# A change to a kernel

A Trainium2 kernel in Tile. Each change is traced through the code before it is run; then its result is given, and at the end why.

## The inputs

From the reference program:

~~~python
D_MODEL = 1024
BATCH = 1
SEQ = 1024
DEPTH = 2
N_MIXERS = 2
N_META = 16
POOL_WINDOWS = (2, 4, 8, 16)
N_POOL_GROUPS = len(POOL_WINDOWS)
POOL_GC = D_MODEL // N_POOL_GROUPS
HEAD_DIM = 64
N_HEADS = D_MODEL // (2 * HEAD_DIM)
V_DIM = 2 * HEAD_DIM
Q_BLOCK = 128
N_BUCKETS = 32
MAX_DISTANCE = 128
D_FF = ((8 * D_MODEL + 3 * 256 - 1) // (3 * 256)) * 256
N_POOL_LAYERS = (DEPTH + 1) // 2
N_ATTN_LAYERS = DEPTH // 2
RMS_EPS = 1e-6
NEG_INF = -1e30
kernel_name = "hybrid_pool_diffattn_swiglu"
_drawn_inputs = setup_inputs
def setup_inputs(seed: int = 0) -> dict:
    key = jax.random.key(seed)
    ks = jax.random.split(key, 20)
    f32 = jnp.float32
    nrm = lambda k, s, sc: jax.random.normal(k, s, f32) * sc
    D, F = D_MODEL, D_FF
    return {
        "x": nrm(ks[0], (BATCH, SEQ, D), 1.0),
        "meta_tokens": nrm(ks[1], (N_META, D), 1.0),
        "rel_bias": nrm(ks[2], (N_BUCKETS, N_HEADS), 0.5),
        "mix_norm_g": 1.0 + nrm(ks[3], (DEPTH, D), 0.05),
        "ffn_norm_g": 1.0 + nrm(ks[4], (DEPTH, D), 0.05),
        "pool_w": nrm(ks[5], (N_POOL_LAYERS, N_POOL_GROUPS, POOL_GC, POOL_GC), POOL_GC ** -0.5),
        "pool_scale": 1.0 + nrm(ks[6], (N_POOL_LAYERS, D), 0.1),
        "attn_w_qkv": nrm(ks[7], (N_ATTN_LAYERS, D, 3 * D), D ** -0.5),
        "attn_w_o": nrm(ks[8], (N_ATTN_LAYERS, D, D), D ** -0.5),
        "lambda_q1": nrm(ks[9], (N_ATTN_LAYERS, HEAD_DIM), 0.1),
        "lambda_k1": nrm(ks[10], (N_ATTN_LAYERS, HEAD_DIM), 0.1),
        "lambda_q2": nrm(ks[11], (N_ATTN_LAYERS, HEAD_DIM), 0.1),
        "lambda_k2": nrm(ks[12], (N_ATTN_LAYERS, HEAD_DIM), 0.1),
        "subln_g": 1.0 + nrm(ks[13], (N_ATTN_LAYERS, V_DIM), 0.05),
        "ffn_w_gate": nrm(ks[14], (DEPTH, D, F), D ** -0.5),
        "ffn_w_up": nrm(ks[15], (DEPTH, D, F), D ** -0.5),
        "ffn_w_down": nrm(ks[16], (DEPTH, F, D), F ** -0.5),
        "final_norm_g": 1.0 + nrm(ks[17], (D,), 0.05),
    }
def setup_inputs(seed=0):
    import zlib
    import numpy as np
    out = dict(_drawn_inputs(seed))
    spreads = {}
    factors = {}
    for name, (base, spread) in spreads.items():
        noise = np.random.default_rng([zlib.crc32(name.encode()), seed]).standard_normal(out[name].shape)
        drawn = base * np.exp(spread * noise) if base else spread * noise
        out[name] = __import__('jax').numpy.asarray(drawn.astype(out[name].dtype))
    for name, factor in factors.items():
        out[name] = (out[name] * factor).astype(out[name].dtype)
    return out
~~~

## The kernel

This version passes the check below. Parts that the changes do not touch are left out, as marked.

~~~python
import math
from contextlib import ExitStack, nullcontext
import numpy as np
import concourse.bass as bass
import concourse.tile as tile
from concourse import mybir
F32 = mybir.dt.float32
F32R = mybir.dt.float32r
AF = mybir.ActivationFunctionType
ALU = mybir.AluOpType
AX = mybir.AxisListType
P = 128
D = 1024
KT = D // P
N_META = 16
SEQ = 1024
L = SEQ + N_META
# ... lines 18 to 20 left out
HD = 64
WC = (348, 348, 344)
C0 = (0, 348, 696)
NCH = 3
WMAX = 348
# ... lines 26 to 32 left out
FINLAG = (0, 14, 7)
LASTPOOL = 3
PAIRS = {1: 0, 3: 2, 5: 4, 7: 6}
OUTS = ({0: 0, 2: 1, 4: 3, 6: 5, 7: 7}, PAIRS, PAIRS)
JOB = 6
NPRE = 3
EARLY = 4
HALF = 512
OFF1 = {1: 0, 2: 512, 0: 768}
W1 = {1: 512, 2: 256, 0: 256}
NT = 6
NRING = 5
PLAN = [1, 0, 1, 2, 1, 0, 2, 13]
PLANB = [4, 3, 2, 6, 0, 3, 2, 1]
PLAN6 = [1, 5, 1, 2, 1, 13, 1, 1]
PLAN6B = [3, 2, 0, 4, 0, 0, 3, 3]
PLAN7 = [3, 4, 1, 1, 0, 2, 10, 0]
PLAN7B = [8, 1, 4, 7, 0, 9, 1, 3]
KB = 116
NKB = 9
NBUCK = 32
MAXDIST = 128
EPS = 1e-6
NEG = -1e30
LAMBDA_INIT = 0.8 - 0.6 * math.exp(-0.3 * 1)
BW = 240
NU = BW + P - 1
VCOLS = {"mix0": 0, "ffn0": 8, "mix1": 16, "ffn1": 24, "fin": 32, "pscale": 40, "subg": 48}
PACE = {1: (1, 0.75, 1, 1, 0.7), 2: (4, 1, 1, 1.5, 0.7)}
ORD = {getattr(mybir.EngineType, n) for n in ("PE","Activation","DVE","Pool",)}
def kblocks(n):
    return [(b, min(KB, L - b * KB)) for b in range(-(-n // KB))]
def drain(*gens):
    gens = list(gens)
    while gens:
        for g in list(gens):
            if next(g, gens) is gens:
                gens.remove(g)
def fill(gen, n):
    for _ in range(n):
        next(gen, None)
def weave(main, side):
    debt = 0.0
    for lead in side:
        debt += lead or 0.0
        while debt >= 1.0:
            next(main, None)
            debt -= 1.0
def seq(*gens):
    for g in gens:
        yield from g
class Trunk:
    def __init__(self, ctx, tc, ap):
        self.ctx, self.tc, self.nc, self.ap = ctx, tc, tc.nc, ap
        nc = self.nc
        self.const = ctx.enter_context(tc.tile_pool(name="const", bufs=1))
        self.xnp = ctx.enter_context(tc.tile_pool(name="xnp", bufs=6))
# ... lines 90 to 96 stand in the diff
        c = self.const
        self.ident = c.tile([P, P], F32, name="ident")
        self.ones = c.tile([P, P], F32, name="ones")
        self.vec = c.tile([P, 49], F32, name="vec")
        self.eps = c.tile([P, 1], F32, name="eps")
        self.flip = c.tile([P, P], F32, name="flip")
        nc.vector.memset(self.ones, 1.0)
        nc.vector.memset(self.eps, EPS)
        self.hs = None
        self.pre = {0: {"w": {}}}
    def gcol(self, nm, k):
        o = VCOLS[nm] + k
        return self.vec[:, o : o + 1]
    def psb(self, nm):
        return self.psB.tile([P, 512], F32, tag="b", name=nm)
    def psa(self, nm):
        return self.psA.tile([P, 2, 512], F32, tag="a", name=nm)
    def slot(self, i, dt, nm):
        return self.keep.tile([P, 3 * WMAX], dt, tag=f"d{i}", name=nm)
    def small(self, dt, nm):
        return self.keep.tile([P, WMAX], dt, tag="ah", bufs=7, name=nm)
    def fetch_w(self, src, pool, nm, tag, raw=None):
        if raw is None:
            raw = self.wp.tile([P, D], F32, tag="raw", bufs=2, name=f"raw_{nm}")
        self.nc.sync.dma_start(raw, src)
        return raw, pool, nm, tag
    def split_w(self, raw, pool, nm, tag, eng=None, pieces=1):
        nc = self.nc
        eng = eng or nc.vector
        if pool is self.keep:
            wh, wl = (self.slot(2 * self.nd + i, F32R, f"{nm}_{s}")[:, :D] for i, s in enumerate("hl"))
            self.nd = (self.nd + 1) % 4
        else:
            wh = pool.tile([P, D], F32R, tag=f"{tag}h", name=f"{nm}_h")
            wl = pool.tile([P, D], F32R, tag=f"{tag}l", name=f"{nm}_l")
        nc.scalar.copy(wh, raw)
        step = D // pieces
        for o in range(0, D, step):
            sl = slice(o, o + step)
            eng.tensor_tensor(wl[:, sl], raw[:, sl], wh[:, sl].bitcast(F32), op=ALU.subtract)
        return wh, wl
    def load_w(self, src, pool, nm, tag, eng=None, pieces=1):
        return self.split_w(*self.fetch_w(src, pool, nm, tag), eng, pieces)
    def mm3(self, out, w, x, first, last, skip=False):
        nc = self.nc
        wh, wl = w
        xh, xl = x
        nc.tensor.matmul(out, wh, xh, start=first, stop=False, skip_group_check=skip)
        nc.tensor.matmul(out, wh, xl, start=False, stop=False, skip_group_check=skip)
        nc.tensor.matmul(out, wl, xh, start=False, stop=last, skip_group_check=skip)
# ... lines 147 to 153 stand in the diff
        late = []
        for k in range(KT):
            if ys:
                next(ys)
# ... lines 158 to 167 stand in the diff
                terms.append(sq)
            elif k:
                eng = nc.vector if (ys and k > LASTPOOL) or (w > WMAX and k % 2) else nc.gpsimd
                def add(eng=eng, acc=acc, x=(acc if n else prev), sq=sq):
                    eng.tensor_tensor(acc[:, :w], x[:, :w], sq[:, :w], op=ALU.add)
                if ys and eng is nc.vector:
                    late.append(add)
                else:
                    add()
                n = 1
            else:
                n = 0
            prev = sq
        for _ in range(lag):
            yield
        if ys:
# ... lines 184 to 190 stand in the diff
    def rstd_tail(self, out, terms, w, nm, wide=False, ps=None):
        nc = self.nc
        acc = terms[0]
        if wide:
            pair = self.psa(f"msr_{nm}")
# ... lines 196 to 209 stand in the diff
                src = st[:n, 2, c0:c1]
                nc.vector.tensor_reduce(src, ps[:n, : nt * ncol].rearrange("p (i j) -> p j i", j=ncol)[:, c0:c1, :], op=ALU.add, axis=AX.X)
            nc.scalar.activation(st[:n, 0, c0:c1], src, AF.Sqrt, bias=self.eps[:n], scale=1.0 / D)
            nc.vector.reciprocal(st[:n, 1, c0:c1], st[:n, 0, c0:c1])
        yield
# ... lines 215 to 220 stand in the diff
        out = {}
        drain(self.rstd_gen(out, h, a, b, nm, lag))
        return out[nm]
    def norm_gen(self, out, h, c, a, b, g, nm, lag=9, npool=3, acc=None, wide=False, ps=None):
        nc = self.nc
        w = b - a
        o = {}
        yield from self.rstd_gen(o, h, a, b, nm, lag, wide) if acc is None else self.rstd_tail(o, acc, w, nm, wide, ps)
        r = o[nm]
        yield
        xh = self.xnp.tile([P, KT, XW], F32R, tag="xx", name=f"xh_{nm}")
        xl = self.xnp.tile([P, KT, XW], F32R, tag="xx", name=f"xl_{nm}")
        for k in range(KT):
            t = self.tp.tile([P, WMAX], F32, tag="xt", bufs=3, name=f"xt_{nm}_{k}")
            nc.vector.scalar_tensor_tensor(t[:, :w], h[:, k, a:b], self.gcol(g, k), r[:, :w], op0=ALU.mult, op1=ALU.mult)
            nc.scalar.copy(xh[:, k, a:b], t[:, :w])
            eng = nc.gpsimd if (k % 2 == 1 and k // 2 < npool) else nc.vector
            eng.tensor_tensor(xl[:, k, a:b], t[:, :w], xh[:, k, a:b].bitcast(F32), op=ALU.subtract)
            yield
        out[c] = (xh, xl)
    def norm_split(self, h, c, a, b, g, nm, lag=9, npool=3):
        out = {}
        drain(self.norm_gen(out, h, c, a, b, g, nm, lag, npool))
        return out[c]
    def new_h(self, nm, cs=range(NCH)):
        pools = (self.keep, self.keep, self.hp2)
        return [pools[c].tile([P, KT, WMAX], F32, tag=f"h{c}", name=f"h{c}_{nm}") for c in cs]
    def open_ffn_pools(self, ctx):
        tc = self.tc
        self.fp = ctx.enter_context(tc.tile_pool(name="fp", bufs=7, reuse_waits="tile"))
        self.tp = ctx.enter_context(tc.tile_pool(name="tp", bufs=2, reuse_waits="tile"))
        self.hp2 = ctx.enter_context(tc.tile_pool(name="hp2", bufs=1, reuse_waits="tile"))
    def band_setup(self, mx, raw):
        nc = self.nc
        zero = self.tp.tile([P, WMAX], F32, tag="xt", bufs=3, name="zero")[:, :ZPAD]
        self.bt = mx.tile([P, ZPAD + 4 * (BANDW + ZPAD)], F32R, name="bt")
        self.bdl = mx.tile([P, 4, HALO], F32R, name="bdl")
        nc.vector.memset(zero, 0.0)
        nc.vector.tensor_copy(self.bt[:, :ZPAD], zero)
        body = self.bt[:, ZPAD:].rearrange("p (g n) -> p g n", g=4)
        for g in range(4):
            nc.vector.tensor_copy(body[:, g, BANDW:], zero)
        for j in range(2):
            g = slice(2 * j, 2 * j + 2)
            nc.vector.tensor_copy(body[:, g, :BANDW], raw[j][:, : 2 * BANDW].rearrange("p (g n) -> p g n", g=2))
        self.bt0 = []
        for g in range(4):
            d = raw[g // 2][:, 2 * BANDW + (g % 2) * HALO : 2 * BANDW + (g % 2) * HALO + HALO]
            nm = f"bt0_{g}"
            t = self.fp.tile([P, WMAX], F32R, tag="al", name=nm) if g % 2 else self.small(F32R, nm)
            nc.gpsimd.tensor_copy(t[:, HALO:256], body[:, g, HALO:256].bitcast(F32))
            nc.gpsimd.tensor_copy(t[:, :HALO], d)
            nc.gpsimd.tensor_tensor(self.bdl[:, g, :], d, t[:, :HALO].bitcast(F32), op=ALU.subtract)
            self.bt0.append(t)
    def tok_tile(self, c):
        n = WC[c] + (HALO if c else 0)
        return self.xnp.tile([P, 3, D], F32, tag="xx", name=f"tr_{c}"), [min(P, n - P * j) for j in range(3)]
    def tok_load(self, c, tok, order=(0, 1, 2)):
        nc, ap = self.nc, self.ap
        lead = HALO if c else 0
        xl, rows = tok
        for j in order:
            r = rows[j]
            t0 = C0[c] - lead + P * j
            nc.sync.dma_start(xl[:r, j, :], ap["xtok"][t0 : t0 + r])
        return xl, rows
    def tok_tools(self, c, raw, rows):
# ... lines 288 to 290 left out
        st = [self.tp.tile([P, 3], F32, tag="tst", bufs=6, name=f"tst_{c}_{j}") for j in range(3)]
        def stat(j):
            r = rows[j]
# ... lines 294 to 296 left out
        def hi(j, eng):
            r = rows[j]
# ... lines 299 to 302 left out
            else:
                eng.tensor_scalar(xh[:r, j, :], src, rs, None, op0=ALU.mult)
        def lo(j):
            r = rows[j]
            nc.vector.scalar_tensor_tensor(xl[:r, j, :], raw[:r, j, :], st[j][:r, 2:3], xh[:r, j, :].bitcast(F32), op0=ALU.mult, op1=ALU.subtract)
        return xh, xl, stat, hi, lo
    def pool_mm(self, c, ps, k, t, j, start, stop):
        xh, xl, rows = t
# ... lines 311 to 314 left out
        r = rows[j]
# ... lines 316 to 321 left out
        xh, xl, _ = t
        g, fs = k // 2, slice(k * P, k * P + P)
        self.nc.tensor.matmul(ps[:, :HALO], xh[:, 0, fs], self.bdl[:, g, :], start=False, stop=False)
    def pool_split(self, c, ps, ks, pp):
        nc = self.nc
        w = WC[c]
        for k in ks:
            ph = self.small(F32R, f"ph_{c}_{k}")
            nc.scalar.activation(ph[:, :w], ps[k][:, :w], AF.Copy, scale=self.gcol("mix0", k))
            pl = self.fp.tile([P, WMAX], F32R, tag="al", name=f"pl_{c}_{k}")
            pp[k] = ph[:, :w], pl[:, :w]
        for k in ks:
            ph, pl = pp[k]
            nc.vector.scalar_tensor_tensor(pl, ps[k][:, :w], self.gcol("mix0", k), ph.bitcast(F32), op0=ALU.mult, op1=ALU.subtract)
    def pool_out(self, c, m, pp, pw):
# ... lines 337 to 343 left out
        self.nc.vector.scalar_tensor_tensor(h[:, m, :w], ps[:, :w], self.gcol("pscale", m), h[:, m, :w], op0=ALU.mult, op1=ALU.add)
    def start(self, mx, tok, raw_band, pw, pre, nxt, load_rest):
# ... lines 346 to 348 left out
        rows = tok[1]
        xh, xl, stat, hi, lo = self.tok_tools(0, *tok)
        t = (xh, xl, rows)
# ... lines 352 to 354 left out
        for _ in range(NWARM):
# ... lines 356 to 381 left out
        acc = self.tp.tile([P, WMAX], F32, tag="acc", bufs=3, name="acc_f00")
        terms = [acc]
# ... lines 384 to 389 left out
        def square(g):
            for m in (2 * g, 2 * g + 1):
                sq = sqs[m] = self.tp.tile([P, WMAX], F32, tag="sq", bufs=4, name=f"sq_f00_{m}")
                nc.scalar.activation(sq[:, :w], h[:, m, :w], AF.Square)
                if m > NPRE:
                    if m % 2:
                        nc.vector.tensor_tensor(sq[:, :w], sqs[m - 1][:, :w], sq[:, :w], op=ALU.add)
                        terms.append(sq)
                elif m:
                    nc.gpsimd.tensor_tensor(acc[:, :w], (acc if m > 1 else sqs[0])[:, :w], sq[:, :w], op=ALU.add)
# ... lines 400 to 406 left out
        def norm():
            ng.append(self.norm_gen(out, h, 0, 0, w, "ffn0", "f00", acc=terms, ps=ms[0]))
            next(ng[0])
# ... lines 410 to 415 left out
        steps = {
# ... lines 417 to 425 left out
            "n": norm, "r": lambda: next(ng[0]), "x": load_rest,
        }
        for nm in START.split():
            steps[nm]()
        ng = ng[0]
        drain(ng)
# ... lines 432 to 435 left out
    def mix_gen(self, c, tok, pw, terms, lead, rate, given):
        nc = self.nc
        acc = terms[0]
# ... lines 439 to 452 left out
        def square(g):
            for m in (2 * g, 2 * g + 1):
                sq = self.tp.tile([P, WMAX], F32, tag="sq", bufs=4, name=f"sq_f0{c}_{m}")
                nc.scalar.activation(sq[:, :w], h[:, m, :w], AF.Square)
                if m > 5:
                    terms.append(sq)
                elif m:
                    nc.gpsimd.tensor_tensor(acc[:, :w], (acc if m > 1 else pp["sq"])[:, :w], sq[:, :w], op=ALU.add)
                pp["sq"] = sq
# ... lines 462 to 473 left out
    def ffn(self, l, xn, rng, done, head=None, hook=None, tailhook=None, nf=2, pre=None, begin=None, cs=range(NCH)):
# ... lines 475 to 477 left out
        def phase_a(f, c, g, u, by_k=False):
# ... lines 479 to 488 left out
            st = self.tp.tile([P, WMAX], F32, tag="silu", bufs=3, name=f"s_{l}_{f}_{c}")
            nc.scalar.activation(st[:, :w], ps[:, 0, :w], AF.Silu)
            at = st
            nc.vector.tensor_tensor(at[:, :w], ps[:, 1, :w], st[:, :w], op=ALU.mult)
            ah = self.small(F32R, f"ah_{l}_{f}_{c}")
            al = self.fp.tile([P, WMAX], F32R, tag="al", name=f"al_{l}_{f}_{c}")
# ... lines 495 to 515 left out
        for j, fs in enumerate(chunks):
# ... lines 517 to 522 left out
            if first:
# ... lines 524 to 528 left out
                if True:
                    for n, c in enumerate(cs):
                        main = seq(*[phase_a(f, c, *ws[f], True) for f in fs], phase_b(j, fs, c))
                        if head and n + 1 < NCH:
                            weave(main, head(n + 1))
                        drain(main)
                if hook:
                    hook()
            elif j == 1:
                self.nd = 0
                tw = self.twist0(xn)
                run = seq(*[phase_a(f, c, *ws[f]) for c in (1, 0, 2) for f in fs])
                while not next(tw):
                    fill(run, 3)
                while not next(tw):
                    fill(run, 2)
                drain(run)
            elif last:
                drain(self.down0(j - 1, acts), tw)
                for f in fs:
                    load_d(f)
                aa = [seq(*[phase_a(f, c, *ws[f]) for f in fs]) for c in cs]
                drain(seq(aa[0], aa[1], phase_b(j, fs, cs[0])))
                drain(phase_b(j, fs, cs[1], range(HOLD)), done(cs[0]))
                drain(aa[2])
                drain(phase_b(j, fs, cs[1], range(HOLD, KT)))
                tailhook()
                drain(phase_b(j, fs, cs[2]), done(cs[1]))
                drain(done(cs[2]))
            else:
                sg = {}
                drain(self.gate0(j, xn, sg))
                drain(self.down0(j - 1, acts))
                drain(self.up0(j, xn, sg, acts))
# ... lines 563 to 568 left out
    def unit0(self, src, nm):
        t = self.ring0(nm)
        hi, lo = t[:, :HALF], t[:, HALF:]
# ... lines 572 to 577 left out
    def t0(self, nm):
        tags = ("silu", "sq", "acc", "xt", "sq", "silu", "acc", "xt", "sq", "silu", "acc", "xt", "sq")
        self.nt0 = getattr(self, "nt0", -1) + 1
        tag = tags[self.nt0 % len(tags)]
        return self.tp.tile([P, WMAX], F32, tag=tag, bufs=4 if tag == "sq" else 3, name=nm)
    def twist0(self, xn):
        V = self.nc.vector
        rows = [self.slot(i, F32R, f"tw_{i}") for i in range(8)]
        def row(i):
            return rows[i // 3][:, i % 3 * WMAX : i % 3 * WMAX + WMAX]
        T = self.T0 = {(n, hl, k): row((n - 1) * 8 + hl * 4 + k) for n in (1, 2, 3) for hl in range(2) for k in range(4)}
        for k in range(4):
            for hl in range(2):
                T[4, hl, k] = xn[1][hl][:, k, :WMAX]
        def part(j, i, k):
            return [xn[j][hl][:, 4 * i + k, :WMAX].bitcast(F32) for hl in range(2)]
        def pair(n, k):
            return [T[n, hl, k] for hl in range(2)]
        def diff(nm, a, b, op=ALU.subtract):
# ... lines 597 to 627 left out
    def wino0(self, p, nm, src, xn, use):
        nc, ap = self.nc, self.ap
        V, G = nc.vector, nc.gpsimd
        held = {}
# ... lines 632 to 639 left out
        A = {(i + 1, k + 1): raw[i][:, k * HALF : k * HALF + HALF] for i in range(2) for k in range(2)}
        w2 = WC[2]
        xw = self.psa(f"xw_{nm}0_{p}")
        X, W = (xw[:, i, :WMAX] for i in range(2))
# ... lines 644 to 663 left out
        Y = bank("y0")[:, :WMAX]
# ... lines 665 to 681 left out
        Z = bank("z0")[:, :WMAX]
# ... lines 683 to 689 left out
    def gate0(self, p, xn, s):
# ... lines 691 to 697 left out
        yield from self.wino0(p, "g", "gate", xn, use)
    def up0(self, p, xn, s, acts):
        nc = self.nc
        def use(i, j, t):
            d = s.pop((i, j)) if j == 2 else t
            nc.vector.tensor_tensor(d, t, d if j == 2 else s.pop((i, j)), op=ALU.mult)
            ah = self.small(F32R, f"ah0_{p}_{i}_{j}")[:, : WC[j]]
            al = self.fp.tile([P, WMAX], F32R, tag="al", name=f"al0_{p}_{i}_{j}")[:, : WC[j]]
            self.split(d, ah, al)
            acts[2 * p + i, j] = (ah, al)
        yield from self.wino0(p, "u", "up", xn, use)
    def down0(self, p, acts):
# ... lines 710 to 712 left out
        for q in range(2):
            u = [self.unit0(raw[i][:, q * HALF : q * HALF + HALF], f"d0_{p}_{q}{i}") for i in range(2)]
# ... lines 715 to 724 left out
    def setup_bias(self):
# ... lines 726 to 730 left out
        with tc.tile_pool(name="su", bufs=1) as su:
# ... lines 732 to 744 left out
            pr = su.tile([P, 2, HD], F32, name="pr")
            nc.vector.tensor_tensor(pr[:, 0, :], lv[:, 0, :], lv[:, 1, :], op=ALU.mult)
            nc.vector.tensor_tensor(pr[:, 1, :], lv[:, 2, :], lv[:, 3, :], op=ALU.mult)
            sm = su.tile([P, 2], F32, name="sm")
            nc.vector.tensor_reduce(sm, pr, op=ALU.add, axis=AX.X)
# ... lines 750 to 752 left out
            nc.vector.tensor_scalar(self.subg, self.gcol("subg", 0), 1.0 - LAMBDA_INIT, None, op0=ALU.mult)
# ... lines 754 to 762 left out
    def attn_prep(self, h):
# ... lines 764 to 774 left out
        v = self.keep.tile([P, KT, WMAX], F32R, tag=f"h{c}", name=f"vhl_{h}").rearrange("p k n -> p (k n)")
        s["vhl"] = v[:KB, : NKB * 2 * P].rearrange("p (b n) -> p b n", n=2 * P)
# ... lines 777 to 780 left out
    def proj_step(self, h, s, xn, step):
# ... lines 782 to 797 left out
        if wi == 0:
            o -= N_META
            sc = HD ** -0.5
            for m in range(2):
# ... lines 802 to 804 left out
                nc.vector.scalar_tensor_tensor(q[oth, o : o + w], ps[own, :w], sc, q[own, o : o + w].bitcast(F32), op0=ALU.mult, op1=ALU.subtract)
# ... lines 806 to 820 left out
    def v_split(self, h, s, c):
# ... lines 822 to 824 left out
        for i, (kb, rows) in enumerate(kblocks(L)[3 * c : 3 * c + 3]):
            nc.tensor.transpose(pt[:rows, i, :], vt[:, i * KB : i * KB + rows], self.ident)
        full = 3 if c < 2 else 2
        parts = [(0, full, KB)] + ([(2, 3, L - 8 * KB)] if c == 2 else [])
        for i0, i1, rows in parts:
            vh = s["vhl"][:rows, 3 * c + i0 : 3 * c + i1, 0:P]
            vl = s["vhl"][:rows, 3 * c + i0 : 3 * c + i1, P : 2 * P]
            nc.scalar.copy(vh, pt[:rows, i0:i1, :])
            nc.vector.tensor_tensor(vl, pt[:rows, i0:i1, :], vh.bitcast(F32), op=ALU.subtract)
# ... lines 834 to 843 left out
    def scores(self, h, s, i):
# ... lines 845 to 863 left out
        def score(out, m, ka, kb, low):
            if low:
                nc.tensor.matmul(out, qz[m], s["kl"][:, ka:kb], start=False, stop=True)
            else:
                nc.tensor.matmul(out, s["qs", m][:, qsl], s["kd", m][:, ka:kb], start=True, stop=False)
# ... lines 869 to 881 left out
        if nseg == 1:
            tail = t[:, :, w - bw : w]
            nc.vector.tensor_tensor(tail, tail, bias.unsqueeze(1).to_broadcast([P, 2, bw]), op=ALU.add)
            nc.vector.tensor_reduce(negm, t[:, :, :w], op=ALU.max, axis=AX.X, negate=True)
        for m in (1, 0):
            nm = negm[:, m : m + 1]
            if nseg == 2:
                tail = main[m][:, nseg - 1, w - bw : w]
                nc.vector.tensor_tensor(tail, tail, bias, op=ALU.add)
# ... lines 891 to 905 left out
            if m:
                nc.vector.tensor_tensor(rs[:, 1:2], rs[:, 1:2], self.lam, op=ALU.mult)
                nc.gpsimd.tensor_scalar(e[:, :n], e[:, :n], rs[:, 1:2], 1.0, op0=ALU.mult, op1=ALU.mult)
            E[m] = e
        nc.vector.scalar_tensor_tensor(E[0][:, :n], E[0][:, :n], rs[:, 0:1], E[1][:, :n], op0=ALU.mult, op1=ALU.subtract)
        nb = -(-n // KB)
        end = min(nb * KB, L)
# ... lines 913 to 915 left out
    def flip_a(self, h, i, a):
# ... lines 917 to 919 left out
        ah = self.ap_pool.tile([KB, NKB, P], F32R, tag="ath", bufs=1, name=f"ath_{h}_{i}")
        al = self.ap_pool.tile([KB, NKB, P], F32R, tag="atl", bufs=1, name=f"atl_{h}_{i}")
        for b0 in range(0, len(bl), 4):
            grp = bl[b0 : b0 + 4]
            pt = self.psb(f"at_{h}_{i}_{b0}").rearrange("p (b n) -> p b n", n=P)
            for j, (kb, rows) in enumerate(grp):
                nc.tensor.transpose(pt[:rows, j, :], a[:, kb * KB : kb * KB + rows], self.ident)
            rows = grp[0][1]
            assert all(r == rows for _, r in grp)
            hv = ah[:rows, b0 : b0 + len(grp), :]
            nc.scalar.copy(hv, pt[:rows, : len(grp), :])
            nc.vector.tensor_tensor(al[:rows, b0 : b0 + len(grp), :], pt[:rows, : len(grp), :], hv.bitcast(F32), op=ALU.subtract)
        return ah, al
    def attend(self, h, s, i, aa, o8, ssq):
# ... lines 934 to 938 left out
        def full(j):
            kb, rows = bl[j]
            nc.tensor.matmul(po[:, : 2 * P], ah[:rows, kb, :], s["vhl"][:rows, kb, :], start=j == 0, stop=j == nl)
        for j in range(nl):
            full(j)
        for kb, rows in bl:
            nc.tensor.matmul(po[:, :P], al[:rows, kb, :], s["vhl"][:rows, kb, :P], start=False, stop=False)
# ... lines 946 to 950 left out
    def finish_head(self, h, o8, ssq):
# ... lines 952 to 956 left out
        nc.gpsimd.tensor_tensor(o8, o8, r8.unsqueeze(2).to_broadcast([P, 8, P]), op=ALU.mult)
        return o8
    def store_head(self, h, o8, ox, rng):
        nc = self.nc
        for j in range(2):
# ... lines 962 to 970 left out
            for p0, p1, hv, lv in pieces:
                src = pt[:, p0 - lo : p1 - lo]
                nc.scalar.activation(hv, src, AF.Copy, scale=self.subg)
                nc.vector.scalar_tensor_tensor(lv, src, self.subg, hv.bitcast(F32), op0=ALU.mult, op1=ALU.subtract)
# ... lines 975 to 982 left out
    def part8(self, t, hl, k):
        o = k * HALF if k < 6 else (2 * hl + k - 6) * HALF
        return (t[0][hl] if k < 6 else t[1][0])[:, o : o + HALF]
    def load_ox(self, j, t, h0, h1):
        lo = HALF * j
        for hl in range(2):
            for a, b in ((h0, min(h1, 6)), (max(h0, 6), h1)):
                if a < b:
                    src = self.odram[a:b, hl, :, lo : lo + HALF].rearrange("h p n -> p h n")
                    o = a * HALF if a < 6 else (2 * hl + a - 6) * HALF
                    dst = t[0][hl] if a < 6 else t[1][0]
                    self.nc.sync.dma_start(dst[:, o : o + (b - a) * HALF].rearrange("p (h n) -> p h n", n=HALF).bitcast(F32), src)
    def wo_early_gen(self, oxs, ws):
        nc = self.nc
        q = HALF // 2
# ... lines 998 to 1015 left out
    def attention(self, xn, rng):
        tc = self.tc
        self.odram = tc.dram_tile((NH, 2, P, SEQ), F32, name="odram")
        with tc.tile_pool(name="att", bufs=1, reuse_waits="tile") as apool, tc.tile_pool(name="att_s", bufs=4, reuse_waits="tile") as sp:
# ... lines 1020 to 1035 left out
            for h in range(NH):
                nxt = None
                if h + 1 < NH:
# ... lines 1039 to 1042 left out
                    plan = PLAN
                    after = PLANB
                    if h == NH - 2:
# ... lines 1046 to 1048 left out
                        plan, after = PLAN6, PLAN6B
                    filler = self.proj_gen(h + 1, nxt, xn, order)
                    if h == NH - 2:
                        filler = seq(filler, self.wo_early_gen(ox, ws))
                else:
                    plan, after = PLAN7, PLAN7B
                o8 = apool.tile([P, 8, P], F32, tag="o8", bufs=2, name=f"o8_{h}")
                ssq = sp.tile([P, 8], F32, tag="ssq", bufs=2, name=f"ssq_{h}")
                for i in range(8):
                    n = plan[i]
# ... lines 1059 to 1134 left out
    def tt(self, nm, dt=F32):
        return self.tmp.tile([P, HALF], dt, tag="t", name=nm)
    def norm_half(self, j, g, nm, out):
# ... lines 1138 to 1140 left out
        for k in range(KT):
            sq = self.tt(f"sq_{nm}_{k}")
            nc.scalar.activation(sq, h[:, k, :], AF.Square)
            if k % 4 == 0:
                accs.append(sq)
            else:
                eng = nc.vector if k > 3 else nc.gpsimd
                eng.tensor_tensor(accs[-1], accs[-1], sq, op=ALU.add)
# ... lines 1149 to 1157 left out
        pr = self.psb(f"mr_{nm}")
        for i in range(4):
            nc.tensor.matmul(pr[:, i * P : i * P + P], st[:, 1, i : i + 1].to_broadcast([P, P]), self.ident, start=True, stop=True)
        r = self.tt(f"r_{nm}")
        nc.scalar.copy(r, pr)
# ... lines 1163 to 1166 left out
        for k in range(KT):
            t = self.tt(f"xt_{nm}_{k}")
            nc.vector.scalar_tensor_tensor(t, h[:, k, :], self.gcol(g, k), r, op0=ALU.mult, op1=ALU.mult)
# ... lines 1170 to 1177 left out
    def unit(self, src, nm, pool=None, tag="u", eng=None, f2=False):
        t = (pool or self.ring).tile([P, 2, HALF], F32R, tag=tag, name=nm)
# ... lines 1180 to 1190 left out
    def twist_gen(self, x):
# ... lines 1192 to 1195 left out
        def diff(nm, a, b, op=ALU.subtract, eng=V):
# ... lines 1197 to 1206 left out
        tq = {(n, hl): self.tq.tile([P, 4, HALF], F32R, tag=f"T{n}{hl}", name=f"T{n}{hl}") for n, hl in ((3, 1), (2, 0), (2, 1), (1, 0), (1, 1))}
        self.T = {}
        for k in range(4):
# ... lines 1210 to 1212 left out
            o = (4 + k % 2) * HALF
            self.T[3, 0, k] = x[k // 2][1][0][:, o : o + HALF]
# ... lines 1215 to 1236 left out
    def acts1(self, ps, f, lo, w, s, ah, al):
# ... lines 1238 to 1240 left out
        nc.vector.tensor_tensor(st[:, :w], ps[:, 1, :w], st[:, :w], op=ALU.mult)
        self.split(st[:, :w], ah[:, s, lo : lo + w], al[:, s, lo : lo + w])
    def plain_up(self, f, x, lo, w, gu, s, a):
        j, o = divmod(lo, HALF)
# ... lines 1245 to 1252 left out
    def gu_units(self, f, nm, late=None):
        ap = self.ap
        raw = self.raw2([ap["gate"][FT + f], ap["up"][FT + f]], f"raw_{nm}")
        return [[self.unit(raw[:, g, i * HALF : i * HALF + HALF], f"{nm}_{g}{i}", *((late, f"e{g}{i}") if late and g + i else ())) for i in range(2)] for g in range(2)]
    def wino(self, p, nm, src, x, use):
        nc, ap = self.nc, self.ap
        V, G = nc.vector, nc.gpsimd
        held = {}
        def hold(i, j, b):
            if nm == "u" and i == j == 1:
                t = self.actp.tile([P, HALF], F32, tag="ex", name=f"c{nm}_{p}_{i}{j}")
# ... lines 1264 to 1272 left out
        A = {(i + 1, k + 1): raw[:, i, k * HALF : k * HALF + HALF] for i in range(2) for k in range(2)}
# ... lines 1274 to 1312 left out
        put(0, 1, X)
        put(1, 1, X)
        yield
    def new_a(self, p):
        return [self.actp.tile([P, 2, 2 * HALF], F32R, tag=f"a{i}", name=f"a{i}_{p}") for i in "hl"]
    def gate_gen(self, p, x, s):
        def use(i, j, t):
            s[i, j] = t
            self.nc.scalar.activation(t, t, AF.Silu)
        yield from self.wino(p, "g", "gate", x, use)
    def up_gen(self, p, x, s, a):
        def use(i, j, t):
            self.nc.vector.tensor_tensor(t, t, s.pop((i, j)), op=ALU.mult)
            self.split(t, *(v[:, i, j * HALF : j * HALF + HALF] for v in a))
        yield from self.wino(p, "u", "up", x, use)
    def down_raw(self, p):
        return self.raw2([self.ap["down"][FT + 2 * p + i] for i in range(2)], f"raw_d_{p}")
    def down_unit(self, p, raw, q, pool=None, tag="u"):
        return self.unit(raw[:, :, 2 * q * P : 2 * q * P + 2 * P], f"d_{p}_{q}", pool, tag, f2=True)
    def down_mm(self, ps, u, e, a, lo, w, fs, first, last):
        for i in fs:
            ww = [t[:, i * 2 * P + e * P : i * 2 * P + e * P + P] for t in u]
            self.mm3(ps, ww, [t[:, i, lo : lo + w] for t in a], first and i == fs[0], last and i == fs[-1])
    def down_add(self, m, lo, w, ps):
        h = self.H[:, m, lo : lo + w]
        self.nc.vector.tensor_tensor(h, h, ps, op=ALU.add)
    def down_gen(self, p, a):
        raw = self.down_raw(p)
        for q in range(4):
            u = self.down_unit(p, raw, q)
            for e in range(2):
                m = 2 * q + e
                for lo in (0, HALF):
                    ps = self.psb(f"yd_{p}_{m}_{lo}")
                    self.down_mm(ps, u, e, a, lo, HALF, (0, 1), True, True)
                    self.down_add(m, lo, HALF, ps)
                yield
    def down_chunk(self, p, us, a, lo, w):
        for m in range(KT):
            ps = self.psb(f"yd_{p}_{m}_{lo}")[:, :w]
            self.down_mm(ps, us[m // 2], m % 2, a, lo, w, (0, 1), True, True)
            self.down_add(m, lo, w, ps)
            yield
    def down_last(self, p, us, a, lo, w):
        ps = [self.psa(f"yd_{p}_0_{lo}")[:, 0, :w]] + [self.psb(f"yd_{p}_{m}_{lo}")[:, :w] for m in range(1, 5)]
        for m in range(5):
            self.down_mm(ps[m], us[m // 2], m % 2, a, lo, w, (0,), True, False)
        yield a[0][:, 1, lo:]
        for m in range(KT):
            if m > 4:
                ps.append(self.psb(f"yd_{p}_{m}_{lo}")[:, :w])
                self.down_mm(ps[m], us[m // 2], m % 2, a, lo, w, (0,), True, False)
            self.down_mm(ps[m], us[m // 2], m % 2, a, lo, w, (1,), False, True)
            self.down_add(m, lo, w, ps[m])
            yield
    def final_rstd(self, c, ro, ys=None, extra=None):
# ... lines 1369 to 1375 stand in the diff
            yield
    def final_out(self, c, ro, pk=()):
        nc, ap = self.nc, self.ap
# ... lines 1379 to 1390 stand in the diff
            yield
    def layer1(self, ox, ws, part):
        nc, tc, ap = self.nc, self.tc, self.ap
        NP = FT // 2
        with ExitStack() as right, ExitStack() as left:
            with tc.using_default_side("right"):
                hp = right.enter_context(tc.tile_pool(name="hp", bufs=1, reuse_waits="tile"))
                self.tmp = right.enter_context(tc.tile_pool(name="tmp", bufs=NT, reuse_waits="tile"))
            self.H = H = hp.tile([P, KT, 2 * HALF], F32, name="H")
            self.hh = [H[:, :, j * HALF : j * HALF + HALF] for j in range(2)]
            for j in range(2):
                nc.sync.dma_start(self.hh[j], self.hdram[:, :, N_META + j * HALF : N_META + j * HALF + HALF])
            x = {}
            wr = []
            for i in range(2):
                t = self.keep.tile([P, KT, WMAX], F32R, tag=f"h{i}", name=f"wor_{i}").rearrange("p k n -> p (k n)")
                raw = self.wp.tile([P, D], F32, tag="raw", bufs=2, name=f"raw_wor_{i}")
                nc.sync.dma_start(raw, ap["wo2"][i])
                self.split(raw, t[:, :D], t[:, D : 2 * D])
                wr.append((t[:, :D], t[:, D : 2 * D]))
            for m in range(4):
                ws[m] = self.load_w(ap["wo"][m], self.keep, f"wo_{m}", "d")
            drain(self.wo_last(ox[0], wr))
            n0 = self.norm_half(0, "ffn1", "f10", x)
            drain(self.wo_gen(list(range(4, KT)) + list(range(4)), ox[1], ws, part), n0)
            self.wk.close()
            self.rawp = left.enter_context(tc.tile_pool(name="rawp", bufs=2, reuse_waits="tile"))
            self.ring = left.enter_context(tc.tile_pool(name="ring", bufs=NRING, reuse_waits="tile"))
            self.actp = left.enter_context(tc.tile_pool(name="actp", bufs=1, reuse_waits="tile"))
            self.z = [self.actp.tile([P, HALF], F32, tag=f"z{i}", name=f"z{i}") for i in range(4)]
            a = self.new_a(0)
            n1 = self.norm_half(1, "ffn1", "f11", x)
            gu = {}
            def plain(j, f):
                if f not in gu:
                    gu[f] = self.gu_units(f, f"c{f}{j}")
                yield from self.plain_up(f, x, j * HALF, HALF, gu[f], f % 2, a)
            def paced(gen, side, step):
                for n, _ in enumerate(gen):
                    if n % step == step - 1 and side:
                        if next(side[0], True):
                            side.clear()
            drain(seq(plain(0, 0), plain(0, 1)), n1)
            del gu[0]
            tqx = ExitStack()
            self.tq = tqx.enter_context(tc.tile_pool(name="tq", bufs=1, reuse_waits="tile"))
            tw = self.twist_gen(x)
            paced(seq(plain(1, 1), plain(1, 0)), [tw], 4)
            paced(self.down_gen(0, a), [tw], 2)
            a = self.new_a(1)
            one = [tw]
            paced(seq(plain(1, 2), plain(1, 3)), one, 4)
            while one and not next(tw):
                pass
            del gu[2]
            paced(seq(plain(0, 3), plain(0, 2)), [tw], 3)
            for p in range(2, NP - 1):
                s = {}
                drain(self.gate_gen(p, x, s))
                drain(self.down_gen(p - 1, a))
                a = self.new_a(p)
                drain(self.up_gen(p, x, s, a))
            p = NP - 1
            drain(tw)
# ... lines 1455 to 1461 stand in the diff
            down = self.down_gen(p - 1, prev)
            drain(aa(0, 1))
            drain(down)
            drain(aa(0, 2))
            drain(aa(0, 0))
            gu[1] = self.gu_units(2 * p + 1, "e1", late)
            raw = self.down_raw(p)
            us = [self.down_unit(p, raw, q, late, f"d{q}") for q in range(4)]
            drain(aa(1, 1))
            drain(self.down_chunk(p, us, a, OFF1[1], W1[1]))
            ro = {}
            drain(seq(aa(1, 2), self.down_chunk(p, us, a, OFF1[2], W1[2])), self.final_rstd(1, ro))
# ... lines 1474 to 1484 stand in the diff
    def run(self):
        nc, tc, ap = self.nc, self.tc, self.ap
        full = [(0, w) for w in WC]
        tail = [(N_META, WC[0]), (0, WC[1]), (0, WC[2])]
        self.hdram = hdram = tc.dram_tile((P, KT, L), F32, name="hdram")
        with ExitStack() as fctx:
            self.open_ffn_pools(fctx)
            self.hs = self.new_h("0", (0,))
            def load_x(c):
                src = ap["x"][:, KT * C0[c] : KT * (C0[c] + WC[c])].rearrange("p (k n) -> p k n", k=KT)
                for k0 in (0, 4):
                    nc.sync.dma_start(self.hs[c][:, k0 : k0 + 4, : WC[c]], src[:, k0 : k0 + 4, :])
            warm = self.warm = self.const.tile([P, 1], F32, name="warm")
            nc.scalar.activation(warm, self.eps, AF.Sqrt)
            mctx = ExitStack()
            mx = mctx.enter_context(tc.tile_pool(name="mx", bufs=1, reuse_waits="tile"))
            nc.sync.dma_start(self.vec, ap["vecs"])
            tok = {0: self.tok_tile(0)}
            self.tok_load(0, tok[0], (1,))
            raw_band = []
            for j in range(2):
                t = self.tp.tile([P, WMAX], F32, tag="silu", bufs=3, name=f"raw_band{j}")
                n = 2 * (BANDW + HALO)
                nc.sync.dma_start(t[:, :n], ap["band"][:, j * n : j * n + n])
                raw_band.append(t)
            self.tok_load(0, tok[0], (0, 2))
            pw = [self.fetch_w(ap["pw"][j], self.keep, f"pw{j}", "d") for j in range(2)]
            pre = {"gu": {}, "d": {}}
            def fetch_gu(f, sides=(0, 1)):
                if f not in pre["gu"]:
                    pre["gu"][f] = [], self.new_h("w", (2 - f,))[0].rearrange("p k n -> p (k n)")
                jobs, stage = pre["gu"][f]
                for i in sides:
                    n = ("gate", "up")[i]
                    jobs.append(self.fetch_w(ap[n][f], self.wp, f"{n}0_{f}", "w", stage[:, i * D : i * D + D]))
            def load_rest():
                self.hs += self.new_h("0", (1, 2))
                load_x(1)
                load_x(2)
            load_x(0)
            nc.sync.dma_start(self.ident, ap["ident"])
            tok[1] = self.tok_tile(1)
            self.tok_load(1, tok[1], (1,))
            fetch_gu(0, (0,))
            self.tok_load(1, tok[1], (0,))
            fetch_gu(0, (1,))
            self.tok_load(1, tok[1], (2,))
            fetch_gu(1)
            for f in range(2):
                pre["d"][f] = self.fetch_w(ap["down"][f], self.keep, f"down0_{f}", "d")
            nc.sync.dma_start(self.flip, ap["flip"])
            xn0, xn1 = {}, {}
            pws = []
            given = {2: {}}
            def begin():
                pws[:], xn0[0], tok[1], given[1] = self.start(mx, tok[0], raw_band, pw, pre, tok[1], load_rest)
                tok[2] = self.tok_load(2, self.tok_tile(2))
            def head(c):
                w = WC[c]
                acc = self.tp.tile([P, WMAX], F32, tag="acc", bufs=3, name=f"acc_f0{c}")
                terms = [acc]
# ... lines 1546 to 1558 left out
                for n, _ in enumerate(self.norm_gen(xn0, self.hs[c], c, 0, w, "ffn0", f"f0{c}", acc=terms)):
# ... lines 1560 to 1563 left out
            def done(c):
                yield from self.norm_gen(xn1, self.hs[c], c, 0, WC[c], "mix1", f"m1{c}", wide=c > 0)
# ... lines 1566 to 1570 left out
        ox, ws, part = self.attention(xn1, tail)
# ... lines 1572 to 1607 left out
def kernel(**inputs):
    import concourse.bacc as _bacc
    from concourse.bass_utils import run_bass_kernel_spmd as _run
# ... lines 1611 to 1649 left out
~~~

## The check

Each version is built for the chip and then run in the instruction-level simulator with its race detector on. The run must end, and the outputs must be finite and agree with the reference within bounds. A version can fail by a data race, a semaphore race, a deadlock, NaN or inf, wrong values, a read of memory that it has not written, or a refusal by the build. The simulator fills memory that was never written with NaN and refuses most reads of bytes that still belong to an earlier tile. Tile gives a tile its slot at its first write; tiles of one tag take their slots in the order in which the code first writes them, while other ready work may be reordered; a deadlock over slots is found when the kernel is built. The race detector takes semaphore waits and drains, with what follows from them, as order. Queue order serves between TensorE's matmuls and transposes, except in the row-tile case below; on another engine it does not order a compute instruction's write after an earlier compute instruction's read, whatever the distance. It also counts as data races, when nothing orders them, two engines on one PSUM bank and 32-partition quadrant, reads included; two matmuls from different row tiles of one tiling mode into one bank and quadrant; and two Pool instructions in which different Q7 cores both read or both write the same 16 partitions, the cores being counted from each operand's start partition. A wait on an engine's compute instruction covers its earlier compute instructions. Most reads of SBUF or PSUM bytes last written under another tensor's name are refused, padding included.

## Change 1, to the kernel above

~~~diff
--- before.py
+++ after.py
@@ -90,7 +90,7 @@
         self.wk = ctx.enter_context(ExitStack())
         self.wp = self.wk.enter_context(tc.tile_pool(name="wp", bufs=4))
         self.keep = self.wk.enter_context(tc.tile_pool(name="keep", bufs=1))
-        self.tw = WMAX
+        self.tw, self.nacc, self.nsq = WMAX, 3, 4
         self.nd = 0
         self.psA = ctx.enter_context(tc.tile_pool(name="psA", bufs=2, space=bass.MemoryType.PSUM))
         self.psB = ctx.enter_context(tc.tile_pool(name="psB", bufs=4, space=bass.MemoryType.PSUM))
@@ -147,7 +147,7 @@
     def rstd_gen(self, out, h, a, b, nm, lag=9, wide=False, ys=None, extra=None):
         nc = self.nc
         w = b - a
-        acc = self.tp.tile([P, self.tw], F32, tag="acc", bufs=3, name=f"acc_{nm}")
+        acc = self.tp.tile([P, self.tw], F32, tag="acc", bufs=self.nacc, name=f"acc_{nm}")
         terms = [acc]
         if ys:
             nc.scalar.activation(self.warm, next(ys)[:, 0:1].bitcast(F32), AF.Sqrt, bias=self.eps, scale=0.0)
@@ -158,10 +158,10 @@
                 next(extra)
                 if late:
                     late.pop()()
-            sq = self.tp.tile([P, self.tw], F32, tag="sq", bufs=4, name=f"sq_{nm}_{k}")
+            sq = self.tp.tile([P, self.tw], F32, tag="sq", bufs=self.nsq, name=f"sq_{nm}_{k}")
             nc.scalar.activation(sq[:, :w], h[:, k, a:b], AF.Square)
             if ys and k == LASTPOOL + 1:
-                acc = self.tp.tile([P, self.tw], F32, tag="acc", bufs=3, name=f"acc2_{nm}")
+                acc = self.tp.tile([P, self.tw], F32, tag="acc", bufs=self.nacc, name=f"acc2_{nm}")
                 terms.append(acc)
                 n = 0
             elif ys and k == KT - 1:
@@ -184,7 +184,8 @@
             drain(extra)
         yield from self.rstd_tail(out, terms, w, nm, wide)
     def stat_mm(self, ps, t, w, i):
-        blk = [(j, min(KB, w - j)) for j in range(0, w, KB)]
+        kb = KB if w % P else P
+        blk = [(j, min(kb, w - j)) for j in range(0, w, kb)]
         for j, (o, n) in enumerate(blk):
             c = i * len(blk) + j
             self.nc.tensor.matmul(ps[:n, c : c + 1], t[:, o : o + n], self.ones[:, 0:1], start=True, stop=True)
@@ -196,14 +197,15 @@
         given = ps is not None
         if not given:
             ps = pair[:, 0, :] if wide else self.psb(f"ms_{nm}")
-        blk = [(j, min(KB, w - j)) for j in range(0, w, KB)]
+        kb = KB if w % P else P
+        blk = [(j, min(kb, w - j)) for j in range(0, w, kb)]
         ncol, nt = len(blk), len(terms)
         rows = min(n for _, n in blk)
         st = self.tp.tile([P, 3, 5], F32, tag="st", bufs=2, name=f"st_{nm}")
         for i, t in enumerate(terms):
             if not given:
                 self.stat_mm(ps, t, w, i)
-        parts = [(0, ncol, KB)] if rows == KB else [(0, ncol - 1, KB), (ncol - 1, ncol, rows)]
+        parts = [(0, ncol, kb)] if rows == kb else [(0, ncol - 1, kb), (ncol - 1, ncol, rows)]
         for c0, c1, n in parts:
             src = ps[:n, c0:c1]
             if nt > 1:
@@ -215,6 +217,8 @@
         pr = pair[:, 1, :] if wide else self.psb(f"mr_{nm}")
         for j, (o, n) in enumerate(blk):
             nc.tensor.matmul(pr[:, o : o + n], st[:n, 1, j : j + 1].to_broadcast([n, P]), self.ident[:n, :n], start=True, stop=True)
+        if nm == "fin0":
+            out[nm, "p"] = pr
         nc.scalar.copy(acc[:, :w], pr[:, :w])
         out[nm] = acc
     def rstd(self, h, a, b, nm, lag=0):
@@ -1369,7 +1373,7 @@
         nc = self.nc
         w, o = W1[c], OFF1[c]
         h = self.H[:, :, o : o + w]
-        for _ in self.rstd_gen(ro, h, 0, w, f"fin{c}", FINLAG[c], c == 1, ys, extra):
+        for _ in self.rstd_gen(ro, h, 0, w, f"fin{c}", FINLAG[c], c > 0, ys, extra):
             if ys:
                 for k in (1, 4, 6):
                     nc.scalar.activation(h[:, k, :], h[:, k, :], AF.Copy, scale=self.gcol("fin", k))
@@ -1379,12 +1383,13 @@
         w, o = W1[c], OFF1[c]
         h = self.H[:, :, o : o + w]
         r = ro[f"fin{c}"]
+        rv = ro.get((f"fin{c}", "p"), r)
         for k in range(KT):
             hk = h[:, k, :]
             if k in pk:
                 nc.gpsimd.tensor_tensor(hk, hk, r[:, :w], op=ALU.mult)
             else:
-                nc.vector.scalar_tensor_tensor(hk, hk, self.gcol("fin", k), r[:, :w], op0=ALU.mult, op1=ALU.mult)
+                nc.vector.scalar_tensor_tensor(hk, hk, self.gcol("fin", k), rv[:, :w], op0=ALU.mult, op1=ALU.mult)
             if k in OUTS[c]:
                 k0 = OUTS[c][k]
                 nc.sync.dma_start(ap["out"].rearrange("(k p) n -> p k n", p=P)[:, k0 : k + 1, o : o + w], h[:, k0 : k + 1, :])
@@ -1455,7 +1460,7 @@
             tqx.close()
             late = left.enter_context(tc.tile_pool(name="late", bufs=1, reuse_waits="tile"))
             self.tp = left.enter_context(tc.tile_pool(name="tpl", bufs=2, reuse_waits="tile"))
-            self.tw = HALF
+            self.tw, self.nacc, self.nsq = HALF, 4, 3
             prev, a = a, self.new_a(p)
             gu = [self.gu_units(2 * p, "e0"), None]
             aa = lambda s, c: self.plain_up(2 * p + s, x, OFF1[c], W1[c], gu[s], s, a)
@@ -1474,11 +1479,22 @@
             o1 = self.final_out(1, ro)
             tail = self.final_rstd(2, ro)
             for n, _ in enumerate(aa(1, 0)):
-                next(tail, None)
+                if n < 6:
+                    next(tail)
                 if n % 2:
                     next(o1)
-            drain(tail)
-            extra = seq(o1, self.final_out(2, ro))
+            o2 = self.final_out(2, ro)
+            def plan():
+                next(tail)
+                next(tail)
+                yield
+                next(o1)
+                yield
+                next(tail, None)
+                yield
+                yield from o1
+                yield from o2
+            extra = plan()
             with tc.manual_schedule(engines=ORD):
                 drain(self.final_rstd(0, ro, self.down_last(p, us, a, OFF1[0], W1[0]), extra))
                 drain(self.final_out(0, ro, (1, 4, 6)))
~~~

### Trace

1. The hunks, in order.
 - `__init__`: adds `nacc=3, nsq=4`.
 - `rstd_gen`: tags "acc" and "sq" take `bufs` from these.
 - `stat_mm` and `rstd_tail`: block size `kb` is 116, or 128 when `w % P` is 0. This touches columns of `ps`, `st`, `ident` and `pr`.
 - `rstd_tail`: for "fin0" it also publishes the PSUM view `pr`.
 - `final_rstd`: `wide` is now `c > 0`, so fin2 moves from two psB banks to one psA pair.
 - `final_out`: the DVE form reads `rv`, which is PSUM for c=0.
 - `layer1`: pool tpl uses acc 4 and sq 3.
 - Tail of `layer1`: `tail` gets at most six steps in the `aa(1, 0)` loop, and the rest runs in `plan()`.

2. Block size. The chunk widths 348, 348 and 344 leave 92, 92 and 88 modulo 128, so `kb` stays 116 there. W1 is 512, 256 and 256, giving 128. For fin1 `blk` is (0,128), (128,128), (256,128), (384,128), so `ncol`=4. For fin0 and fin2 `ncol`=2. `rows == kb`, so `parts` is the single (0, ncol, 128). `stat_mm` computes the same list from the same `w`, so column `i*len(blk)+j` matches the `(i j)` rearrange. `st` has 5 columns, enough for 4. With fin0's three terms, columns 0 to 5 of `ps` are written and read. In the last trip `pr[:, 128:256]` comes from `st[:128,1,1:2]` broadcast to [128,128] and the whole `ident`. Stationary and moving operands stay within 128 rows. No column of `pr[:, :256]` is left unwritten.

3. Do repeated `start=True` matmuls in one bank harm each other? Per the Trainium skill's PSUM page, the flag clears bits and not data, and each of these matmuls is a group of one. Earlier columns survive.

4. Tag "sq" at 3. In fin1 and fin2 only `prev` and `sq` are live. In fin0, trip k=4 opens acc2 and keeps sq4. Trip k=5 puts add(sq4, sq5) in `late`. Trip k=6 runs `late.pop()()` before it creates sq6. Trip k=7 pops add(acc2, sq6), then writes sq7 into sq4's slot, whose last reader was emitted at k=6. At k=7 the tile goes to `terms`, so `late` is empty. The `add` defaults bind acc2 at definition. For these tiles program order on ScalarE and VectorE never waits forward, even under `manual_schedule`.

5. Tag "acc" at 4. First writes in order are fin1, fin2, fin0, acc2_fin0, so four tiles for four slots. fin1's tile is read by `o1` late inside the fin0 section; with three slots acc2 would have had to wait for `o1`, and with four nobody waits. Space: one [P,512] fp32 acc more is 2048 bytes, one sq fewer is 2048 bytes, so the sum is unchanged. "st" has 2 slots, and fin0's takes the one fin1 finished with.

6. Does `tail` finish before `o2` evaluates `ro["fin2"]`? FINLAG[2]=7 gives 7 yields, and `rstd_tail` gives 1, so there are 8 yields and the ninth `next` publishes. The loop gives six for n=0..5, provided `plain_up` yields at least six times. `plan` gives the seventh and eighth before its first yield, and the ninth by `next(tail, None)`. That makes nine, and `o2` starts afterwards. The bare `next(tail)` calls return at yields 1 to 8 and never hit the end. The yield count of `plain_up` lies in left-out lines. Fewer than six would make the key missing; sixteen or more would exhaust `o1` before `plan`. Nothing printed says either holds.

7. `extra` steps. `next(extra)` runs once in each of the 8 k-trips. `plan` has 3 yields, the rest of `o1`, and 8 from `o2`, so at least 11, and no StopIteration is met. With eight yields of `plain_up`, for instance, the loop takes 4 of `o1`, `plan` takes 1, and 3 remain; all eight k of `o1` are emitted. `drain(extra)` after the trips flushes the rest.

8. PSUM slots during fin0. `down_last` takes one psA tile for m=0 and four psB tiles for m=1..4 before its first yield. psB is then full. At k=0, `next(ys)` closes m=0 and adds it, then `next(extra)` runs `tail` into `rstd_tail`, whose `pair` comes from psA. One psA slot is held by m=0, which is already consumed, and the other by earlier gate/up work emitted before. Could PE block forever on `pair`? Each reader that releases either slot is emitted earlier on its engine, so no. At k=2 `pr = pair[:, 1, :]` is in the same tile. psB for m=5 reuses m=1's bank after its `down_add` at k=1. Then `ms_fin0` and `mr_fin0` take psB banks after consumed yd tiles.

9. The new PSUM read. `nc.vector.scalar_tensor_tensor(hk, hk, gcol, rv)` has one tensor in PSUM, output in SBUF, fp32: legal for VectorE. The k in (1, 4, 6) branch on gpsimd keeps `r`, an SBUF tile, so Pool never touches PSUM. `nm == "fin0"` and the key `("fin0","p")` match the lookup, and the final_rstd generator is drained before `final_out(0)` begins. The writer of `pr` is two matmuls under the same tile.

10. Can ScalarE's `copy(acc, pr)` meet VectorE's read of `pr` in one bank? There is no data dependency between them. Both are accesses of the same tile, and Tile serializes any same-bank pair of two engines within a tensor, reads included; the copy comes first in the code, and nothing printed removes waits. The read therefore follows the copy. No tile is requested from psB after `mr_fin0`, so no later tile waits for the late reads.

11. Values in H. fin0 covers columns 768 to 1023, fin2 512 to 767, fin1 0 to 511. `o2` overwrites only its own columns, after fin2's squares, all emitted in `tail`'s first step. The scaling of k=1,4,6 runs once, because FINLAG[0]=0 leaves one yield. Each output DMA follows the writes of its pair in code, and its dependency is tracked.

12. Weighing. The riskiest new access is VectorE's direct read of `mr_fin0` next to ScalarE's copy, closed by same-bank serialization. The riskiest count is the nine steps of `tail`, exact if `plain_up` yields at least six times. No printed line shows a fault, so a pass is expected.

Verdict before the run: it passes the check (chance of passing: 87 in 100).

### Result

The version passed the check. It also gave the right result on a Trainium2 chip.

## Why change 1 passed

A near version deadlocked:

~~~text
DeadlockException: Deadlock detected!
Tile ms_fin2_19814 (needed by I-19816, InstMatmult from kernel.py::191) is waiting for a slot of tag 'b' of pool 'psB' (bufs=4); all of that tag's slots are held by yd_10_1_768_19790, yd_10_2_768_19791, yd_10_3_768_19792, yd_10_4_768_19793.
If the tiles on a line above must be live at the same time, raise bufs= for their tag or give some of them another tag.
  line 1662, in kernel: with tile.TileContext(nc, schedule_with_timeline_sim=True) as tc, ExitStack() as ctx:
~~~

From that version to this one:

~~~diff
--- before.py
+++ after.py
@@ -1374,5 +1374,5 @@
         w, o = W1[c], OFF1[c]
         h = self.H[:, :, o : o + w]
-        for _ in self.rstd_gen(ro, h, 0, w, f"fin{c}", FINLAG[c], c == 1, ys, extra):
+        for _ in self.rstd_gen(ro, h, 0, w, f"fin{c}", FINLAG[c], c > 0, ys, extra):
             if ys:
                 for k in (1, 4, 6):
~~~

The rule, stated by the message and the check: a tile waits for a slot of its tag, and the build refuses a cycle. psB has four slots of tag "b". Before its first yield, `down_last` fills them with yd tiles for m=1 to 4. The m=0 tile sits in psA.

Each yd tile is freed only after `self.down_mm(..., (1,), False, True)` and `self.down_add`, which `down_last` emits for m=1 to 4 in later trips. `plan()` calls `next(tail)` twice before its first yield. The second call enters `rstd_tail`, where `ps = pair[:, 0, :] if wide else self.psb(f"ms_{nm}")` takes a bank.

With `c == 1`, fin2 is not wide and asks psB for ms_fin2. The message shows exactly that: ms_fin2 waits while yd_10_1 to yd_10_4 hold all four slots. The reading that fits is that its matmul precedes, in the fixed order under `manual_schedule`, the matmuls that would release them.

With `c > 0` the sums and the broadcast both come from one psA pair. Of psA's two slots, one is held by m=0, already added at k=0, and the other belonged to gate/up work emitted earlier. Neither needs anything emitted later. In the original kernel `drain(tail)` ran before `down_last` started, so ms_fin2 met none of the yd tiles that `down_last` holds open.

The trace in hindsight. The forecast was right. Step 8 decided it: it counted psB as full with m=1 to 4, placed `pair` in psA, and asked whether PE could block there. The near version's message confirms the full psB. Step 6 rested on the left-out yield count of `plain_up`. Step 7 needed no left-out line: by the line numbers, `next(extra)` directly follows `next(ys)` under `if ys:`, so it runs once in each trip for fin0. The pass settles that at least six yields occur and that fin2's result exists before `final_out(2, ro)` reads it. It also settles step 10's doubt for this checker: ScalarE's copy and VectorE's read of `mr_fin0` are ordered. The chip run gave the right result too.

To carry over. When a generator that allocates PSUM tiles is moved inside one that holds open accumulation tiles, list at each resume point which slots of the tag are held and whether their last matmul and reader are emitted before the new tile is needed.
